# A change to a kernel

A Trainium2 kernel in raw Bass. Each change is traced through the code before it is run; then its result is given, and at the end why.

## The inputs

From the reference program:

~~~python
D_MODEL = 1024
BATCH = 1
SEQ = 1024
DEPTH = 1
HEAD_DIM = 64
N_ATT_HEADS = 6
N_KV_GROUPS = 2
ATT_WIDTH = N_ATT_HEADS * HEAD_DIM
KV_WIDTH = N_KV_GROUPS * HEAD_DIM
N_IDX_HEADS = 8
IDX_DIM = 32
TOPK_MAX = 256
Q_BLOCK = 128
CONV_CHANNELS = 384
SHORT_CONV_K = 3
N_CROSS_HEADS = 4
CROSS_WIDTH = N_CROSS_HEADS * HEAD_DIM
MEM_LEN = 256
N_BRANCHES = 3
D_FF = 2816
FFN_CONV_K = 3
ROPE_THETA = 500000.0
ROPE_FRACTION = 4
NORM_EPS = 1e-6
PROJ_SIZES = (ATT_WIDTH, KV_WIDTH, KV_WIDTH, N_IDX_HEADS * IDX_DIM, IDX_DIM, N_IDX_HEADS,
              3 * CONV_CHANNELS, CROSS_WIDTH, N_BRANCHES * D_MODEL)
PROJ_WIDTH = sum(PROJ_SIZES)
N_MIXERS = 2
N_MEM = 256
MEM_HEADS = 4
MEM_HD = 64
SB_HEADS = 12
SB_HD = 64
SB_BLOCK = 128
HG_HEADS = 6
HG_DK = 128
HG_DV = 128
HG_CHUNK = 64
D_FF_2 = 4 * D_MODEL
D_MIX = SB_HEADS * SB_HD + MEM_HEADS * MEM_HD
SB_PROJ = 3 * SB_HEADS * SB_HD + MEM_HEADS * MEM_HD
N_LAYERS_A = (DEPTH + N_MIXERS - 1) // N_MIXERS
LN_EPS = 1e-5
def setup_inputs(seed=0):
    out = dict(first_inputs(seed))
    for name, value in second_inputs(seed + 1).items():
        if name != "x":
            out[name + "_2"] = value
    return out
def setup_inputs(seed=0):
    import zlib
    import numpy as np
    out = dict(_drawn_inputs(seed))
    spreads = {}
    factors = {'b_gate': 8.0, 'g_mem': 8.0, 'g_ffn': 4.074, 'g_final': 2.702, 'ln_ffn_b_2': 2.782}
    for name, (base, spread) in spreads.items():
        noise = np.random.default_rng([zlib.crc32(name.encode()), seed]).standard_normal(out[name].shape)
        drawn = base * np.exp(spread * noise) if base else spread * noise
        out[name] = __import__('jax').numpy.asarray(drawn.astype(out[name].dtype))
    for name, factor in factors.items():
        out[name] = (out[name] * factor).astype(out[name].dtype)
    return out
~~~

## The kernel

This version passes the check below. Parts that the changes do not touch are left out, as marked.

~~~python
from contextlib import ExitStack
import numpy as np
import concourse.bass as bass
from concourse import mybir
F32 = mybir.dt.float32
F32R = mybir.dt.float32r
ACT = mybir.ActivationFunctionType
ALU = mybir.AluOpType
AX = mybir.AxisListType
P = 128
S = 1024
D = 1024
KB = D // P
TB = S // P
MEM = 256
HD = 64
ATT_H, GROUPS = 6, 2
IDX_H, IDX_D = 8, 32
TOPK = 256
# ... lines 20 to 26 left out
SCALE = HD ** -0.5
IDX_SCALE = (IDX_H * IDX_D) ** -0.5
NEG = -1e30
TAKEN = -3e38
# ... lines 31 to 42 left out
T_FF = T_WO + KB
FULL, REST = FB // FG, FB % FG
# ... lines 45 to 54 left out
FF_USES = 2 * FG + KB
U_KV2 = T_FF + FULL * FF_USES
# ... lines 57 to 63 left out
for _name, _n in (("g_mix", KB), ("g_mem", KB), ("g_ffn", KB), ("g_final", KB), ("ln1_g", KB),
                  ("ln1_b", KB), ("ln2_g", KB), ("ln2_b", KB), ("b_gate", 3 * KB), ("taps_short", 9),
                  ("pick_wi", IDX_H), ("taps_ff", 6 * FB)):
    SMALL[_name] = _at
# ... lines 68 to 75 stand in the diff
HEAD_STEPS = 12
PAIR_STEPS = 2 * HEAD_STEPS
STICK_STEPS = SB_H * HEAD_STEPS
TURN_LAG, PV_LAG = 6, 8
# ... lines 80 to 87 left out
    for _n in range(24):
# ... lines 89 to 98 left out
def score_at(i):
    return P * (i * (i + 1) // 2)
# ... lines 101 to 104 left out
def build(nc, io, out):
    with ExitStack() as ctx:
        base = (nc.sbuf_base + 31) // 32 * 32
        def at(name, shape, dtype, kib):
            return nc.alloc_sbuf_tensor_at(name, shape, dtype, offset=base + int(kib * 1024))
        def sem(name):
            return ctx.enter_context(nc.semaphore(name))
        def pair(name):
            return [sem(f"{name}{s}") for s in range(2)]
# ... lines 114 to 118 left out
        T = at("T", [P, 4, S], F32, 88)
        mats = {name: at(name, [P, P], F32, 104 + 0.5 * n) for n, name in enumerate(MATRICES)}
        ident, ones = mats["ident"], mats["ones"]
# ... lines 122 to 125 left out
        Y0 = 112
        k_f = at("k_f", [P, S], F32, Y0)
        q_f = at("q_f", [P, 3, S], F32, Y0 + 4)
        v_f = at("v_f", [P, TB, P], F32, Y0 + 16)
        score = at("score", [P, score_at(TB)], F32, Y0 + 20)
# ... lines 131 to 145 left out
        qi_hi, qi_lo = (at(n, [P, 2, IDX_S], F32R, 88 + 6 * m) for m, n in enumerate(("qi_hi", "qi_lo")))
        ki_hi, ki_lo = (at(n, [P, S], F32R, Y0 + 98 + 4 * m) for m, n in enumerate(("ki_hi", "ki_lo")))
        stack_in = at("stack_in", [P, 4 * STACK], F32, Y0 + 36)
        stack_mats = at("stack_mats", [P, 4, STACK], F32R, Y0 + 106)
        ki_stack = at("ki_stack", [P, S], F32R, Y0 + 46)
        qi_stack = at("qi_stack", [P, IDX_H, IDX_S], F32R, Y0 + 50)
        yc_hi = at("yc_hi", [P, 3, S], F32R, Y0 + 74)
# ... lines 153 to 161 stand in the diff
        qc2_f = at("qc2_f", [P, 2, S], F32, Y0 + 38)
        y2_f = at("y2_f", [P, KB, S], F32, Y0 + 38)
        qs_hi, qs_lo, ks = (at(n, [P, 3, S], F32R, Y0 + 12 * m) for m, n in enumerate(("qs_hi", "qs_lo", "ks")))
# ... lines 165 to 169 left out
        out_low = at("out_low", [HD, 2, 512], F32, Y0 + 104)
        stay = [at(f"stay{n}", [P, 512], F32, kib) for n, kib in enumerate((96, 98, 100, 102, 107, Y0 + 36, Y0 + 108))]
# ... lines 172 to 175 left out
        row_max, neg_max = tiny[:, 0:8], tiny[:, 8:16]
        row_sum, inv_sum = tiny[:, 16:24], tiny[:, 24:32]
# ... lines 178 to 181 left out
        dense = ctx.enter_context(nc.psum_tensor("dense", [P, 2, S], F32))
        side = ctx.enter_context(nc.psum_tensor("side", [P, 2, S], F32))
        weights_loaded = [sem(f"weights_loaded{r}") for r in range(RAW)]
        weights_rounded, weights_split = sem("weights_rounded"), sem("weights_split")
        tile_done, first_done = sem("tile_done"), sem("first_of_two_done")
        sums_free = pair("sums_free")
        consts_in, tables_in, x_back, out_stored = sem("consts_in"), sem("tables_in"), sem("x_back"), sem("out_stored")
        x_loaded = [sem(f"x_loaded{c}") for c in range(4)]
        mem_loaded, mem2_loaded = sem("mem_loaded"), sem("mem2_loaded")
        met = {e: sem(f"met_{e}") for e in ("pe", "act", "dve")}
        squares, added, summed = sem("squares_ready"), sem("squares_added"), sem("residuals_summed")
        sum_ready, own_ready = sem("sum_ready"), sem("own_sums_ready")
        std_ready, diag_ready, spread_ready = sem("std_ready"), sem("diagonals_ready"), sem("spread_ready")
        scaled, shifted = sem("scaled_ready"), sem("shifted_ready")
        centred, mean_ready = sem("centred_ready"), sem("mean_ready")
        parts = {n: (sem(n + "_rounded"), sem(n + "_split")) for n in (
            "h", "mem", "ym", "yc", "ya", "merged", "h2", "hidden", "x2", "mem2", "y2", "x3", "hidden2")}
        yc_ready = sem("conv_out_ready")
        turned, roped, turn_free = sem("proj_turned"), sem("proj_rotated"), pair("turn_free")
        idx_round, idx_split, stacked, stack_copied = (sem("index_rounded"), sem("index_split"), sem("index_stacked"),
                                                       sem("index_stack_copied"))
        idx_ready, rel_ready, rel_used = sem("index_products"), sem("relu_ready"), sem("relu_used")
# ... lines 204 to 209 stand in the diff
        att_sums, att_free, merged_sum = sem("att_out_ready"), pair("att_out_free"), sem("merged_ready")
        tap_ready, taps_done, acted = sem("first_tap_ready"), sem("taps_done"), sem("hidden_gate_ready")
        product_ready, squared = sem("hidden_product_ready"), sem("hidden_squared")
        v_copied, v_turned, v_rounded, v_split = (sem("stick_values_copied"), sem("stick_values_turned"),
                                                  sem("stick_values_rounded"), sem("stick_values_split"))
        half_done = sem("stick_half_done")
        q_rounded, q_split, k_rounded, k_split = (sem("stick_q_rounded"), sem("stick_q_split"), sem("stick_k_rounded"),
                                                  sem("stick_k_split"))
        z_ready, stay_ready, scanned, w_ready = (sem("z_ready"), sem("stay_ready"), sem("stay_scanned"),
                                                 sem("stick_weights_ready"))
        w_turned, w_round, w_split = sem("stick_weights_turned"), sem("stick_weights_rounded"), sem("stick_weights_split")
        pv_done, low_ready, y_copied = sem("stick_pv_done"), sem("stick_low_parts_ready"), sem("stick_heads_copied")
        x_spilled, x_returned = sem("x_spilled"), [sem(f"x_returned{n}") for n in range(2)]
        spill_gate = nc.dram_tensor("spill_gate", [KB, P, S], F32).ap()
# ... lines 224 to 229 stand in the diff
            return side[:, 0, 512 * (m % 2) + c0:512 * (m % 2) + 512]
        def z_bank(n):
            return side[:, 1, 512 * (n % 2):512 * (n % 2) + chunk(n)[5]]
        def project_bank(p, c, half):
            return dense[:, 1 if p == 0 and c == 1 else 0, 512 * half:512 * half + 512]
# ... lines 235 to 242 left out
        def meet(eng, me, count):
            count[0] += 1
            eng.drain().then_inc(met[me], 1)
            for other in met:
                if other != me:
                    eng.wait_ge(met[other], count[0])
# ... lines 249 to 273 left out
        def _(pool):
            def split(t, r, loads):
                pool.wait_ge(weights_loaded[r], loads)
                pool.tensor_tensor(w_hi[:, r % 2, :], raw[:, r, :], zero[:, 0:1].broadcast_to([P, D]), ALU.add).then_inc(weights_rounded, 1)
# ... lines 278 to 281 left out
            pool.drain()
# ... lines 283 to 298 left out
            def split_part(t, part):
# ... lines 300 to 311 left out
                done = pool.tensor_tensor(w_lo[:, t % 2, half], raw[:, t % RAW, half], w_hi[:, t % 2, half].bitcast(F32),
                                          ALU.subtract)
                if part == 3:
                    done.then_inc(weights_split, 1)
            def stick_steps():
                for n in range(STICK_STEPS):
                    w, width = weights_of(n), chunk(n)[5]
                    pool.wait_ge(scanned, n + 1)
                    pool.tensor_tensor(w[:, 0:width - 1], w[:, 0:width - 1], stay[n % STRIPS][:, 1:width], ALU.mult
                                       ).then_inc(w_ready, 1)
                    if n in SPLIT_W:
# ... lines 323 to 328 stand in the diff
                pool.tensor_tensor(ya_lo[:, :, cols], ya_f[:, :, cols], ya_hi[:, :, cols].bitcast(F32), ALU.subtract
                                   ).then_inc(parts["ya"][1], 1)
            split_tiles(T_ATT + 2, T_KV2)
            for t in range(T_KV2, T_KV2 + 4):
                pool.wait_ge(weights_rounded, t + 1)
                pool.tensor_tensor(w_lo[:, t % 2, :], raw[:, t % RAW, :], w_hi[:, t % 2, :].bitcast(F32), ALU.subtract
# ... lines 335 to 339 left out
        def _(pe):
            met_n, norm_n = [0], {"sq": 0, "added": 0, "summed": 0, "diag": 0}
# ... lines 342 to 358 left out
            def tile(t, u, hi=a_hi, lo=a_lo, blocks=KB, width=S, at_block=0, ready=None, i=0, per=(0, 0),
# ... lines 360 to 364 left out
                product(t % 2, halves(dense, s, width), hi, lo, blocks, at_block, ready).then_inc(done, 1)
# ... lines 366 to 428 left out
            for t in range(T_KI, T_MEM):
# ... lines 430 to 435 left out
                if t == 2:
# ... lines 437 to 444 left out
                    for b in range(TB):
                        last = pe.matmul(side[:, 0, b * IDX_H:b * IDX_H + IDX_H], T[:, 0, b * P:b * P + P],
                                         small[:, SMALL["pick_wi"]:SMALL["pick_wi"] + IDX_H], start=True, stop=True,
                                         skip_group_check=True)
# ... lines 449 to 492 left out
            def probs_turn(n, n0, blocks):
                pe.wait_ge(lg_p, n0 + n + 1)
                if n >= 2:
                    pe.wait_ge(lg_oc, n0 + n - 1)
                for b in range(blocks):
                    last = pe.transpose(dense[:, n % 2, b * P:b * P + P], T[:, n % 2, b * P:b * P + P], ident[:, :])
                last.then_inc(lg_t, 1)
            def memory(u_kv, qc, n0):
                emptied(pe, u_kv + 2)
                emptied(pe, u_kv + 3)
                for mt in range(2):
                    for j in range(2):
                        last = pe.transpose(side[:, 0, mt * MEM + j * P:mt * MEM + j * P + P],
                                            vm_t[:, j, mt * P:mt * P + P], ident[:, :])
                last.then_inc(mturned, 1)
                meet(pe, "pe", met_n)
                for n in range(TB + 2):
                    if n < TB:
                        if n >= 2:
                            pe.wait_ge(lg_exp, n0 + n - 1)
                        for h in range(4):
                            o = 512 * (h % 2) + MEM * (h // 2)
                            r = slice(HD * (h % 2), HD * (h % 2) + HD)
                            last = pe.matmul(side[:, n % 2, o:o + MEM], qc[r, h // 2, n * P:n * P + P], km_f[r, h // 2, :],
                                             start=h < 2, stop=True, skip_group_check=True)
                        last.then_inc(lg_ready, 1)
                    if 1 <= n <= TB:
                        probs_turn(n - 1, n0, KB)
                    if n >= 2:
                        b = n - 2
                        pe.wait_ge(lg_tc, n0 + b + 1)
                        for h in range(4):
                            q = 2 * (h % 2) + h // 2
                            for mt in range(2):
                                last = pe.matmul(dense[:, b % 2, h * P:h * P + P], vm_f[:, mt, h // 2 * P:h // 2 * P + P],
                                                 T[:, 2 + b % 2, (2 * q + mt) * P:(2 * q + mt) * P + P],
                                                 start=h == 0 and mt == 0, stop=mt == 1, skip_group_check=True)
                        last.then_inc(lg_o, 1)
                meet(pe, "pe", met_n)
# ... lines 532 to 534 left out
            def gate_blocks(i):
                for j in range(2):
                    for c in range(4):
# ... lines 538 to 540 left out
                        else:
                            if isinstance(i, int) and j == 0:
                                pe.wait_ge(parts["yc"][1], 3)
                                pe.wait_ge(parts["ym"][1], 2)
                            tile(t, t, hi=yc_hi, lo=yc_lo, blocks=3, i=i, per=(8, 8), done=first_done)
                            if not isinstance(i, int):
                                pe.wait_ge(branch_free[j], i)
# ... lines 548 to 574 stand in the diff
                t = T_ATT + n
                tile(t, t, hi=ya_hi, lo=ya_lo, blocks=3, done=first_done)
                if n >= 2:
                    pe.wait_ge(att_free[n % 2], n // 2)
                product(t % 2, halves(side, n % 2), ya_hi, ya_lo, 3, at_block=3).then_inc(tile_done, 1)
            for n in range(KB):
                if n == 0:
                    two_tiles(T_WO, T_WO, parts["merged"][1], lag=4)
# ... lines 583 to 610 left out
            h2 = parts["h2"][1]
            hidden = parts["hidden"][1]
            repeat(pe, FULL, feed(T_FF, T_FF, 2 * FG, hidden, FG, (FF_TILES, FF_USES), h2, 0))
            for n in range(4):
                tile(T_KV2 + n, U_KV2 + n, hi=m_hi, lo=m_lo, width=MEM, ready=parts["mem2"][1] if n == 0 else None)
            feed(T_REST, U_REST, 2 * REST, hidden, REST, (0, 0), None, FULL * FG)(0)
            rms()
# ... lines 618 to 624 stand in the diff
                    if half == 0:
                        pe.wait_ge(weights_split, t + 1)
                    if c == 0 and p:
                        pe.wait_ge(v_split, 2 * p - 1 + half)
# ... lines 629 to 632 left out
                o, x = project_bank(p, c, half), slice(512 * half, 512 * half + 512)
# ... lines 634 to 646 left out
            def scores(n):
# ... lines 648 to 660 left out
                pe.matmul(z, qs_lo[:, s, q], ks[:, s, k], start=False, stop=True, skip_group_check=True).then_inc(z_ready, 1)
# ... lines 662 to 670 left out
            def values(u):
                head, kind, b = u // HEAD_STEPS, u % HEAD_STEPS // 4, 3 - u % 4
                c0, kb = P * b if kind < 2 else 0, b + 4 * (kind == 1)
                first = u % 4 == 0 and kind < 2
# ... lines 675 to 681 left out
                pe.matmul(o, sv[:, head % 3, kb, :], wt_lo[:, u % 2, c0:512], start=False, stop=group_end(u) is not None,
                          skip_group_check=True).then_inc(pv_done, 1)
# ... lines 684 to 713 left out
        def _(act):
            met_n, norm_n = [0], {"added": 0, "own": 0, "scaled": 0}
# ... lines 716 to 762 left out
            for t in range(2):
                act.activation(qi_hi[:, t, :], qi_f[:, t, TOPK:S], ACT.Copy).then_inc(idx_round, 1)
            for n in range(IDX_H + 1):
                act.wait_ge(stacked, n + 1)
                act.activation(ki_stack[0:STACK, :] if n == 0 else qi_stack[0:STACK, n - 1, :],
                               side[0:STACK, n % 2, 0:S if n == 0 else IDX_S], ACT.Copy).then_inc(stack_copied, 1)
            for n in range(IDX_STEPS):
# ... lines 770 to 773 left out
                act.activation(T[:, n % 2, 0:P * (i + 1)], side[:, n % 2, 0:P * (i + 1)], ACT.Relu).then_inc(rel_ready, 1)
# ... lines 775 to 777 left out
            def memory(yf, y0, n0):
                meet(act, "act", met_n)
                for n in range(TB + 2):
                    if n < TB:
                        act.wait_ge(lg_max, n0 + n + 1)
                        if n >= 2:
                            act.wait_ge(lg_t, n0 + n - 1)
                        for q in range(4):
                            e = 4 * (n % 2) + q
                            last = act.activation(T[:, n % 2, q * MEM:q * MEM + MEM], side[:, n % 2, q * MEM:q * MEM + MEM],
                                                  ACT.Exp, bias=neg_max[:, e:e + 1], scale=SCALE,
                                                  accum_out=row_sum[:, e:e + 1])
                        last.then_inc(lg_exp, 1)
                    if 1 <= n <= TB:
                        copy_turned(n - 1, n0, S)
                    if n >= 2:
                        b = n - 2
                        act.wait_ge(lg_o, n0 + b + 1)
                        heads = dense[:, b % 2, 0:512].rearrange("p (j e q) -> p j e q", j=2, e=2)
                        for e in range(2):
                            r = slice(HD * e, HD * e + HD)
                            last = act.activation(yf[r, y0:y0 + 2, b * P:b * P + P], heads[r, :, e, :], ACT.Copy)
                        last.then_inc(lg_oc, 1)
            def copy_turned(n, n0, width):
                act.wait_ge(lg_t, n0 + n + 1)
                if n >= 2:
                    act.wait_ge(lg_o, n0 + n - 1)
                act.activation(T[:, 2 + n % 2, 0:width], dense[:, n % 2, 0:width], ACT.Copy).then_inc(lg_tc, 1)
            memory(ym_f, 0, 0)
            act.drain()
# ... lines 808 to 813 stand in the diff
                if j:
                    act.wait_ge(conv_used, j)
                act.activation(T[:, 0, :], dense[:, t % 2, :], ACT.Copy).then_inc(sums_free[t % 2], 1)
                act.wait_ge(yc_ready, j + 1)
                act.activation(yc_hi[:, j, :], T[:, 2, :], ACT.Copy).then_inc(parts["yc"][0], 1)
            def gate_blocks(i):
                first = isinstance(i, int)
                for j in range(2):
                    t = T_GATE + 4 * j
                    for c in range(3):
                        b = SMALL["b_gate"] + 3 * j + c
                        act.activation(bias_now[:, :], small[:, b:b + 1] if first else small[:, bass.ds(i * 6 + b, 1)], ACT.Copy)
                        act.drain()
# ... lines 827 to 834 left out
                        act.drain()
                        if c == 0:
                            act.dma_start(spill_gate[bass.ds(i * 2 + j, 1)].rearrange("a p s -> p (a s)")
                                          if not first else spill_gate[j], T[:, j, :]).then_inc(gate_spilled[j], 16)
                    act.wait_ge(part_ready, i * 2 + (j + 1))
                    act.dma_start(spill_part[bass.ds(i * 2 + j, 1)].rearrange("a p s -> p (a s)")
                                  if not first else spill_part[j], gates[:, 2 * j, :]).then_inc(part_spilled[j], 16)
# ... lines 842 to 845 left out
            meet(act, "act", met_n)
            def fetch(j):
                act.dma_start(back[:, 2 * (j % 2), :], spill_gate[j]).then_inc(fetched[j % 2], 16)
# ... lines 849 to 873 stand in the diff
                    fetch(j + 2)
                act.activation(a_hi[:, j, :], T[:, j % 2, :], ACT.Copy).then_inc(parts["merged"][0], 1)
                if j in (KB // 2 - 2, KB - 2):
                    half = slice(0, KB // 2) if j < KB // 2 else slice(KB // 2, KB)
# ... lines 878 to 882 left out
            act.activation(m_hi[:, :, :], m_in[:, :, :], ACT.Copy).then_inc(parts["mem2"][0], 1)
            def gated(i, t0, n_f, f0, per):
                cols = SMALL["taps_ff"] + 6 * f0
                act.drain()
                act.activation(taps_act[:, 0:6 * n_f], small[:, bass.ds(i * (6 * FG) + cols, 6 * n_f)]
                               if not isinstance(i, int) else small[:, cols:cols + 6 * n_f], ACT.Copy)
                act.drain()
                for f in range(n_f):
                    for c in range(2):
# ... lines 892 to 895 left out
                        if f >= 2 or not isinstance(i, int) or f0:
                            act.wait_ge(parts["hidden"][1] if c == 0 else product_ready, i * FG + (f0 + f - 1))
                        act.activation(T[:, slot, :], dense[:, u % 2, :], ACT.Copy,
                                       scale=taps_act[:, 6 * f + 3 * c + 2:6 * f + 3 * c + 3]).then_inc(tap_ready, 1)
# ... lines 900 to 902 left out
                    act.activation(b_hi[:, f, :], T[:, 2 * (f % 2), :], ACT.Copy).then_inc(parts["hidden"][0], 1)
            gu = [T_FF]
            repeat(act, FULL, lambda i: gated(i, T_FF, FG, 0, FF_TILES))
            for n in range(5):
                if n < 4:
# ... lines 908 to 911 left out
                    act.activation(w_hi[:, t % 2, :], raw[:, t % RAW, :], ACT.Copy).then_inc(weights_rounded, 1)
                if n:
                    memory_copy(T_KV2 + n - 1, U_KV2 + n - 1, n - 1, None)
# ... lines 915 to 917 left out
            root(TB, EPS_RMS)
            round_scaled(a_hi, lambda k: x_res[:, k, :], "x2")
            for n in range(2):
# ... lines 921 to 927 stand in the diff
                src, x = project_bank(p, 0, half), slice(512 * half, 512 * half + 512)
                if half:
                    act.wait_ge(tile_done, T_SB + 3 * p + 1)
                else:
                    act.wait_ge(half_done, 3 * p + 1)
                for e in range(2):
                    if 2 * p + e >= 3:
                        act.wait_ge(z_ready, HEAD_STEPS * (2 * p + e - 2))
                    for d in range(2):
                        last = act.activation(qs_hi[HD * d:HD * d + HD, (2 * p + e) % 3, x], src[HD * e:HD * e + HD, :], ACT.Copy,
                                              scale=SCALE)
# ... lines 939 to 949 left out
            def copy_values(p, half):
# ... lines 951 to 954 left out
                act.activation(sv_t[:, 512 * half:512 * half + 512], project_bank(p, 2, half), ACT.Copy).then_inc(v_copied, 1)
# ... lines 956 to 1016 left out
        def _(dve):
            met_n, norm_n = [0], {"sum": 0, "std": 0, "shift": 0, "sq": 0, "added": 0, "summed": 0, "centred": 0}
# ... lines 1019 to 1125 left out
            for n in range(IDX_STEPS):
                i, h = TOPK // P + n // IDX_H, n % IDX_H
                w = P * (i + 1)
                sc = score[:, score_at(i):score_at(i) + w]
                dve.wait_ge(rel_ready, n + 1)
                if h == 0:
                    dve.tensor_scalar(sc, T[:, n % 2, 0:w], wi_f[:, i, h:h + 1], None, ALU.mult).then_inc(rel_used, 1)
                else:
                    dve.drain()
                    dve.scalar_tensor_tensor(sc, T[:, n % 2, 0:w], wi_f[:, i, h:h + 1], sc, ALU.mult, ALU.add
                                             ).then_inc(rel_used, 1)
            dve.drain()
# ... lines 1138 to 1140 left out
            dve.drain()
            def topk_round():
                for i in range(TOPK // P, TB):
                    dve.max(best[:, i - TOPK // P, :], score[:, score_at(i):score_at(i + 1)])
                dve.drain()
                for i in range(TOPK // P, TB):
                    sc = score[:, score_at(i):score_at(i + 1)]
                    dve.match_replace(sc, best[:, i - TOPK // P, :], sc, TAKEN)
                dve.drain()
            def memory(n0, layer):
                dve.wait_ge(mturned, layer + 1)
                dve.tensor_copy(vm_f[:, :, :], side[:, 0, 0:512].rearrange("p (m d) -> p m d", m=2))
                meet(dve, "dve", met_n)
                for n in range(TB):
                    e = 4 * (n % 2)
                    dve.wait_ge(lg_ready, n0 + n + 1)
                    dve.tensor_reduce(row_max[:, e:e + 4], side[:, n % 2, :].rearrange("p (q m) -> p q m", q=4), AX.X,
                                      ALU.max)
                    dve.drain()
                    dve.tensor_scalar(neg_max[:, e:e + 4], row_max[:, e:e + 4], -SCALE, None, ALU.mult
                                      ).then_inc(lg_max, 1)
                    dve.wait_ge(lg_exp, n0 + n + 1)
                    dve.reciprocal(inv_sum[:, e:e + 4], row_sum[:, e:e + 4])
                    dve.drain()
                    for q in range(4):
                        pq = T[:, n % 2, q * MEM:q * MEM + MEM]
                        last = dve.tensor_scalar(pq, pq, inv_sum[:, e + q:e + q + 1], None, ALU.mult)
                    last.then_inc(lg_p, 1)
            memory(0, 0)
# ... lines 1170 to 1175 stand in the diff
                    topk_round()
                emptied(dve, t)
                dve.wait_ge(tile_done, t + 2)
                dve.tensor_tensor(T[:, 1, :], dense[:, (t + 1) % 2, :], T[:, 0, :], ALU.mult
                                  ).then_inc(sums_free[(t + 1) % 2], 1)
                dve.drain().then_inc(conv_used, 1)
                dve.tensor_scalar(T[:, 2, :], T[:, 1, :], par("taps_short", 3 * j + 2), None, ALU.mult)
                for d in (1, 2):
                    dve.drain()
                    dve.scalar_tensor_tensor(T[:, 2, d:S], T[:, 1, 0:S - d], par("taps_short", 3 * j + 2 - d), T[:, 2, d:S],
                                             ALU.mult, ALU.add)
                dve.drain()
# ... lines 1188 to 1190 left out
                dve.drain().then_inc(yc_ready, 1)
                low((yc_hi[:, j, :], yc_lo[:, j, :]), j, T[:, 2, :], "yc", j + 1)
            def gate_blocks(i):
                for j in range(2):
# ... lines 1195 to 1201 left out
                    dve.tensor_tensor(g1, dense[:, (t + 3) % 2, :], g1, ALU.mult).then_inc(sums_free[(t + 3) % 2], 1)
                    dve.wait_ge(tile_done, i * 8 + (t + 4))
                    dve.tensor_tensor(g2, side[:, j, :], g2, ALU.mult).then_inc(branch_free[j], 1)
# ... lines 1205 to 1229 stand in the diff
                    t, m = T_ATT + j // 2, j // 2
                    src = dense[:, t % 2, :] if j % 2 == 0 else side[:, m % 2, :]
                    if j >= 2:
                        dve.wait_ge(parts["merged"][1], j - 1)
# ... lines 1234 to 1240 left out
                    dve.drain()
# ... lines 1242 to 1258 left out
            dve.wait_ge(parts["mem2"][0], 1)
            for k in range(KB):
                dve.tensor_tensor(m_lo[:, k, :], m_in[:, k, :], m_hi[:, k, :].bitcast(F32), ALU.subtract
                                  ).then_inc(parts["mem2"][1], 1)
# ... lines 1263 to 1277 left out
            def gated(i, t0, u0, n_f, f0, per, n0, behind=None):
                cols = SMALL["taps_ff"] + 6 * f0
                dve.drain()
                dve.tensor_copy(taps_dve[:, 0:6 * n_f], small[:, bass.ds(i * (6 * FG) + cols, 6 * n_f)]
                                if not isinstance(i, int) else small[:, cols:cols + 6 * n_f])
                dve.drain()
                for f in range(n_f):
                    for c in range(2):
                        u, slot = u0 + 2 * f + c, 2 * (f % 2) + c
                        dve.wait_ge(tap_ready, i * (2 * FG) + (2 * (f0 + f) + c + 1))
                        for d in (1, 2):
# ... lines 1289 to 1291 left out
                            if d == 1:
                                dve.drain()
                        last.then_inc(sums_free[u % 2], 1)
                        dve.drain().then_inc(taps_done, 1)
                    g, v = T[:, 2 * (f % 2), :], T[:, 2 * (f % 2) + 1, :]
                    dve.wait_ge(acted, i * FG + (f0 + f + 1))
                    dve.tensor_tensor(g, g, v, ALU.mult).then_inc(product_ready, 1)
                    dve.wait_ge(parts["hidden"][0], i * FG + (f0 + f + 1))
                    dve.tensor_tensor(b_lo[:, f, :], g, b_hi[:, f, :].bitcast(F32), ALU.subtract
                                      ).then_inc(parts["hidden"][1], 1)
                down(i, t0 + 2 * n_f, u0 + 2 * n_f, per, n0, behind)
            repeat(dve, FULL, lambda i: gated(i, T_FF, T_FF, FG, 0, FF_TILES, 12))
            gated(0, T_REST, U_REST, REST, FULL * FG, 0, 12 + FULL * KB // 2, behind=lambda n: add_square(n - 1))
# ... lines 1305 to 1311 stand in the diff
            dve.drain()
            def take_q(p, half):
                src, x = project_bank(p, 0, half), slice(512 * half, 512 * half + 512)
                dve.wait_ge(q_rounded, 2 * p + half + 1)
                for e in range(2):
                    r, s = slice(HD * e, HD * e + HD), (2 * p + e) % 3
                    for d in range(2):
                        last = dve.scalar_tensor_tensor(qs_lo[HD * d:HD * d + HD, s, x], src[r, :], SCALE,
                                                        qs_hi[r, s, x].bitcast(F32), ALU.mult, ALU.subtract)
# ... lines 1321 to 1347 left out
            for n in range(STICK_STEPS + PV_LAG + 1):
                e = n - PV_LAG - 1
                if e >= 0 and group_end(e) is not None:
                    head, th = group_end(e) // 2, group_end(e) % 2
                    dve.wait_ge(low_ready, group_end(e) + 1)
                    dve.tensor_tensor(y2_f[HD * (head % 2):HD * (head % 2) + HD, head // 2, 512 * th:512 * th + 512],
                                      out_bank(th)[0:HD, :], out_low[:, th, :], ALU.add).then_inc(y_copied, 1)
# ... lines 1355 to 1440 left out
        at = 0
# ... lines 1442 to 1519 left out
    same, to = r[:, None] % IDX_D == np.arange(STACK)[None, :] % IDX_D, np.arange(STACK)[None, :] // IDX_D
    c["stack_mats"] = np.concatenate([same * np.isin(to, g) for g in ((0, 1), (2,), (0, 2), (1,))], axis=1)
    tab = np.zeros((P, 4, S), np.float32)
    for n, half in ((0, 4), (2, 8)):
# ... lines 1524 to 1563 left out
~~~

## The check

Each version is built for the chip and then run in the instruction-level simulator with its race detector on. The run must end, and the outputs must be finite and agree with the reference within bounds. A version can fail by a data race, a semaphore race, a deadlock, NaN or inf, wrong values, a read of memory that it has not written, or a refusal by the build. The simulator fills memory that was never written with NaN and refuses most reads of bytes that still belong to an earlier tile. The race detector takes semaphore waits and drains, with what follows from them, as order. Queue order serves between TensorE's matmuls and transposes, except in the row-tile case below; on another engine it does not order a compute instruction's write after an earlier compute instruction's read, whatever the distance. It also counts as data races, when nothing orders them, two engines on one PSUM bank and 32-partition quadrant, reads included; two matmuls from different row tiles of one tiling mode into one bank and quadrant; and two Pool instructions in which different Q7 cores both read or both write the same 16 partitions, the cores being counted from each operand's start partition. A wait on an engine's compute instruction covers its earlier compute instructions. Most reads of SBUF or PSUM bytes last written under another tensor's name are refused, padding included.

## Change 1, to the kernel above

~~~diff
--- before.py
+++ after.py
@@ -68,8 +68,19 @@
     _at += _n
 SMALL_N = _at
 IDX_STEPS = (TB - TOPK // P) * IDX_H
-DSA_PLAN = [(i, h) for i in range(TB) for h in range(ATT_H)]
+DSA_PLAN = [(i, g) for i in range(TB) for g in range(GROUPS)]
 DSA_STEPS = len(DSA_PLAN)
+REP = ATT_H // GROUPS
+DSA_KEYS = [(s, kb) for s, (i, g) in enumerate(DSA_PLAN) for kb in range(i + 1)]
+DSA_X0 = [DSA_KEYS.index((s, 0)) for s in range(DSA_STEPS)] + [len(DSA_KEYS)]
+DSA_LEAD, DSA_LAG = 3, 2
+def bound_at(s, j):
+    first, last = DSA_X0[s - 2] - 1, DSA_X0[s - 1] - 2
+    return first + (last - first) * j // (REP - 1)
+BOUND_AT = {}
+for _n in range(REP * DSA_LEAD, REP * DSA_STEPS):
+    BOUND_AT.setdefault(bound_at(_n // REP, _n % REP), []).append(_n)
+DUP_AT = {bound_at(s, 0) - 1: s for s in range(DSA_LEAD + 1, DSA_STEPS)}
 IDX_S = S - TOPK
 STACK = 3 * IDX_D
 MATRICES = ("ident", "ones", "swap_att", "swap_idx", "rep_ki", "rep_swap_ki", "causal_q", "strict_q")
@@ -153,9 +164,19 @@
         yc_lo = at("yc_lo", [P, 3, S], F32R, Y0 + 86)
         gates = at("gates", [P, 4, S], F32, Y0 + 38)
         ya_f = at("ya_f", [P, 3, S], F32, Y0 + 38)
-        ya_hi = at("ya_hi", [P, 3, S], F32R, Y0 + 50)
-        ya_lo = at("ya_lo", [P, 3, S], F32R, Y0 + 62)
-        back = at("back", [P, 4, S], F32, Y0 + 74)
+        ya_hi = at("ya_hi", [P, 3, S], F32R, Y0 + 58)
+        ya_lo = at("ya_lo", [P, 3, S], F32R, Y0 + 70)
+        back = at("back", [P, 4, S], F32, Y0 + 82)
+        k_stack = at("k_stack", [P, GROUPS, S], F32R, Y0 + 98)
+        v_ones = [at(f"v_ones{g}", [P, TB, P], F32, Y0 + (54, 106)[g]) for g in range(GROUPS)]
+        mask_r = at("mask_r", [P, score_at(TB)], F32R, Y0 + 20)
+        att_w = at("att_weights", [P, 4, REP * P], F32, 24)
+        qd_hi, qd_lo = (at(n, [P, 4, REP, P], F32R, 30 + 6 * m) for m, n in enumerate(("qd_hi", "qd_lo")))
+        masked_out = at("masked_logits", [P, 2, S], F32, 42)
+        ident3 = at("ident3", [P, REP, P], F32R, 50)
+        bound_row = at("bound_row", [1, 2, REP * P], F32R, 52)
+        one_row = at("one_row", [1, P], F32R, 55)
+        att_inv = at("att_inverse", [HD, 2, REP * P], F32, 56)
         x_res = at("x_res", [P, KB, S], F32, Y0)
         b_hi = at("b_hi", [P, FG, S], F32R, Y0 + 38)
         b_lo = at("b_lo", [P, FG, S], F32R, Y0 + 54)
@@ -204,6 +225,12 @@
         mturned = sem("mem_values_turned")
         lg_ready, lg_max, lg_exp, lg_p = sem("logits_ready"), sem("row_max_ready"), sem("exp_ready"), sem("probs_ready")
         lg_t, lg_tc, lg_o, lg_oc = (sem("probs_turned"), sem("probs_copied"), sem("heads_ready"), sem("heads_copied"))
+        kv_round, kv_split, picked, masked = sem("kv_rounded"), sem("kv_split"), sem("keys_picked"), sem("masks_ready")
+        dup_round, dup_split = sem("queries_rounded"), sem("queries_split")
+        d_ready, d_max, d_neg = sem("bound_logits_ready"), sem("row_bound_ready"), sem("bounds_negated")
+        d_row, d_rowc = sem("bound_rows_turned"), sem("bound_rows_copied")
+        d_logits, d_exp, d_out = sem("att_logits_ready"), sem("att_weights_ready"), sem("att_values_done")
+        d_inv, d_copied = sem("att_inverse_ready"), sem("att_heads_copied")
         conv_used = sem("conv_gate_used")
         part_ready, branch_free = sem("partial_ready"), pair("branch_free")
         gate_spilled, part_spilled, fetched = pair("gate_spilled"), pair("partial_spilled"), pair("fetched")
@@ -224,6 +251,14 @@
         spill_x = nc.dram_tensor("spill_x", [P, KB, S], F32).ap()
         spill_part = nc.dram_tensor("spill_part", [KB, P, S], F32).ap()
         block = ctx.enter_context(nc.Block())
+        def att_logit_bank(x):
+            return dense[:, 0, 512 * (x % 2):512 * (x % 2) + REP * P]
+        def att_out_bank(s):
+            return dense[:, 1, 512 * (s % 2):512 * (s % 2) + REP * P]
+        def bound_bank(s):
+            return side[0:1, (REP * s + REP - 1) % 2, 0:REP * P]
+        def group_rows(g):
+            return slice(HD * g, HD * g + HD)
         def out_bank(kind, c0=0):
             return dense[:, 1, 512 * (kind > 0) + c0:512 * (kind > 0) + 512]
         def turn_bank(m, c0=0):
@@ -323,6 +358,10 @@
                         t, part = SPLIT_W[n]
                         split_part(T_SB + t, part)
             split_tiles(RAW, T_ATT + 2)
+            pool.wait_ge(picked, 1)
+            for i in range(TOPK // P, TB):
+                sc = slice(score_at(i), score_at(i + 1))
+                pool.tensor_scalar(mask_r[:, sc], score[:, sc], TAKEN / 2, NEG, ALU.is_gt, ALU.mult).then_inc(masked, 1)
             for i in range(TB):
                 cols = slice(i * P, i * P + P)
                 pool.wait_ge(parts["ya"][0], i + 1)
@@ -548,27 +587,57 @@
                             product(t % 2, halves(side, j), ym_hi, ym_lo, 2, at_block=3).then_inc(tile_done, 1)
             repeat(pe, 4, gate_blocks)
             meet(pe, "pe", met_n)
-            for n in range(DSA_STEPS + 2):
-                if n < DSA_STEPS:
-                    i, h = DSA_PLAN[n]
-                    r = slice(HD * (h // 3), HD * (h // 3) + HD)
-                    if n >= 2:
-                        pe.wait_ge(lg_max, TB + n - 1)
-                    for c in range(0, P * (i + 1), 512):
-                        e = min(P * (i + 1), c + 512)
-                        last = pe.matmul(side[:, n % 2, c:e], q_f[r, h % 3, i * P:i * P + P], k_f[r, c:e], start=True,
-                                         stop=True)
-                    last.then_inc(lg_ready, 1)
-                if 1 <= n <= DSA_STEPS:
-                    probs_turn(n - 1, TB, DSA_PLAN[n - 1][0] + 1)
+            pe.wait_ge(kv_split, GROUPS)
+            def bound_logits(n):
+                s, j = n // REP, n % REP
+                i, g = DSA_PLAN[s]
+                pe.wait_ge(dup_split, s + 1)
                 if n >= 2:
-                    b = n - 2
-                    i = DSA_PLAN[b][0]
-                    pe.wait_ge(lg_tc, TB + b + 1)
-                    for kb in range(i + 1):
-                        last = pe.matmul(dense[:, b % 2, 0:P], v_f[:, kb, :], T[:, 2 + b % 2, kb * P:kb * P + P],
-                                         start=kb == 0, stop=kb == i)
-                    last.then_inc(lg_o, 1)
+                    pe.wait_ge(d_max, n - 1)
+                if n >= REP + 1 and j == 1:
+                    pe.wait_ge(d_rowc, s)
+                for c in range(0, P * (i + 1), 512):
+                    e = min(P * (i + 1), c + 512)
+                    last = pe.matmul(side[:, n % 2, c:e], qd_hi[:, s % 4, j, :], k_stack[:, g, c:e], start=True, stop=True)
+                last.then_inc(d_ready, 1)
+                if j == REP - 1:
+                    pe.wait_ge(d_neg, s + 1)
+                    for h in range(REP):
+                        e = REP * (s % 2) + h
+                        last = pe.matmul(bound_bank(s)[:, h * P:h * P + P], neg_max[:, e:e + 1], ident[:, :], start=True,
+                                         stop=True, skip_group_check=True)
+                    last.then_inc(d_row, 1)
+            def att_logits(x):
+                s, kb = DSA_KEYS[x]
+                i, g = DSA_PLAN[s]
+                keys = slice(kb * P, kb * P + P)
+                if kb == 0:
+                    pe.wait_ge(d_rowc, s + 1)
+                    pe.wait_ge(masked, max(0, i - 1) + 1)
+                if x >= 2:
+                    pe.wait_ge(d_exp, x - 1)
+                o = att_logit_bank(x)
+                pe.matmul(o, k_stack[:, g, keys], qd_hi[:, s % 4, :, :], start=True, stop=False)
+                pe.matmul(o, k_stack[:, g, keys], qd_lo[:, s % 4, :, :], start=False, stop=False)
+                pe.matmul(o, mask_r[:, score_at(i) + kb * P:score_at(i) + kb * P + P], ident3[:, :, :], start=False, stop=False)
+                pe.matmul(o, one_row[:, :], bound_row[:, s % 2, :], start=False, stop=True).then_inc(d_logits, 1)
+            def att_values(x):
+                s, kb = DSA_KEYS[x]
+                i, g = DSA_PLAN[s]
+                if kb == 0 and s >= 2:
+                    pe.wait_ge(d_copied, s - 1)
+                pe.wait_ge(d_exp, x + 1)
+                pe.matmul(att_out_bank(s), v_ones[g][:, kb, :], att_w[:, x % 4, :], start=kb == 0, stop=kb == i
+                          ).then_inc(d_out, 1)
+            for n in range(REP * DSA_LEAD):
+                bound_logits(n)
+            for x in range(len(DSA_KEYS) + DSA_LAG):
+                if x < len(DSA_KEYS):
+                    att_logits(x)
+                for n in BOUND_AT.get(x, ()):
+                    bound_logits(n)
+                if x >= DSA_LAG:
+                    att_values(x - DSA_LAG)
             meet(pe, "pe", met_n)
             pe.wait_ge(parts["ya"][1], TB)
             for n in range(KB // 2):
@@ -618,7 +687,7 @@
             two_tiles(T_MEM2, U_MEM2, parts["x2"][1])
             emptied(pe, U_MEM2)
             emptied(pe, U_MEM2 + 1)
-            memory(U_KV2, qc2_f, TB + DSA_STEPS)
+            memory(U_KV2, qc2_f, TB)
             def project(p, c, half, begin, end):
                 t = T_SB + 3 * p + c
                 if begin == 0:
@@ -808,6 +877,11 @@
             for k in range(2):
                 act.activation(ym_hi[:, k, :], ym_f[:, k, :], ACT.Copy).then_inc(parts["ym"][0], 1)
             meet(act, "act", met_n)
+            for g in range(GROUPS):
+                act.activation(k_stack[group_rows(g), g, :], k_f[group_rows(g), :], ACT.Copy).then_inc(kv_round, 1)
+            for g in range(GROUPS):
+                act.activation(v_ones[g][:, :, 0:HD], v_f[:, :, HD * g:HD * g + HD], ACT.Copy)
+                act.activation(v_ones[g][:, :, HD:P], v_f[:, :, HD * g:HD * g + HD], ACT.Copy, bias=1.0, scale=0.0)
             for j in range(3):
                 t = T_CONV + 3 * j
                 act.wait_ge(tile_done, t + 1)
@@ -849,25 +923,43 @@
                 act.dma_start(back[:, 2 * (j % 2) + 1, :], spill_part[j]).then_inc(fetched[j % 2], 16)
             fetch(0)
             fetch(1)
+            def att_high(i):
+                act.wait_ge(d_copied, GROUPS * (i + 1))
+                act.activation(ya_hi[:, :, i * P:i * P + P], ya_f[:, :, i * P:i * P + P], ACT.Copy).then_inc(parts["ya"][0], 1)
+            def round_queries(s):
+                i, g = DSA_PLAN[s]
+                if s >= 4:
+                    act.wait_ge(d_logits, DSA_X0[s - 3])
+                for half in (g, 1 - g):
+                    last = act.activation(qd_hi[group_rows(half), s % 4, :, :], q_f[group_rows(g), :, i * P:i * P + P], ACT.Copy)
+                last.then_inc(dup_round, 1)
+            def copy_bounds(s):
+                act.wait_ge(d_row, s + 1)
+                if s >= 2:
+                    act.wait_ge(d_logits, DSA_X0[s - 1])
+                act.activation(bound_row[:, s % 2, :], bound_bank(s), ACT.Copy).then_inc(d_rowc, 1)
+            for s in range(DSA_LEAD + 1):
+                round_queries(s)
+            for s in range(DSA_LEAD - 1):
+                copy_bounds(s)
+            for x in range(len(DSA_KEYS) + DSA_LAG + 1):
+                if x < len(DSA_KEYS):
+                    act.wait_ge(d_logits, x + 1)
+                    if x >= 4:
+                        act.wait_ge(d_out, x - 3)
+                    act.activation(att_w[:, x % 4, :], att_logit_bank(x), ACT.Exp, scale=SCALE).then_inc(d_exp, 1)
+                if x + 1 in DSA_X0[1:DSA_STEPS - 1]:
+                    copy_bounds(DSA_X0.index(x + 1) + 1)
+                if x in DUP_AT:
+                    round_queries(DUP_AT[x])
+                e = x - DSA_LAG - 1
+                if e >= 0 and e + 1 in DSA_X0:
+                    s = DSA_X0.index(e + 1) - 1
+                    if s % GROUPS == 1 and s > 1:
+                        att_high(s // GROUPS - 1)
+            att_high(TB - 1)
+            meet(act, "act", met_n)
             act.dma_start(m_in[:, :, :], io["mem2_t"]).then_inc(mem2_loaded, 16)
-            for n in range(DSA_STEPS + 2):
-                if n < DSA_STEPS:
-                    w, e = P * (DSA_PLAN[n][0] + 1), n % 8
-                    act.wait_ge(lg_max, TB + n + 1)
-                    act.activation(T[:, n % 2, 0:w], T[:, n % 2, 0:w], ACT.Exp, bias=neg_max[:, e:e + 1], scale=SCALE,
-                                   accum_out=row_sum[:, e:e + 1]).then_inc(lg_exp, 1)
-                if 1 <= n <= DSA_STEPS:
-                    copy_turned(n - 1, TB, P * (DSA_PLAN[n - 1][0] + 1))
-                if n >= 2:
-                    i, h = DSA_PLAN[n - 2]
-                    r = slice(HD * (h // 3), HD * (h // 3) + HD)
-                    act.wait_ge(lg_o, TB + n - 1)
-                    act.activation(ya_f[r, h % 3, i * P:i * P + P], dense[r, n % 2, 0:P], ACT.Copy).then_inc(lg_oc, 1)
-                    if h == ATT_H - 1:
-                        act.wait_ge(lg_oc, TB + n - 1)
-                        act.activation(ya_hi[:, :, i * P:i * P + P], ya_f[:, :, i * P:i * P + P], ACT.Copy
-                                       ).then_inc(parts["ya"][0], 1)
-            meet(act, "act", met_n)
             for j in range(KB):
                 act.wait_ge(merged_sum, j + 1)
                 if j + 2 < KB:
@@ -921,7 +1013,7 @@
                 memory_copy(T_MEM2 + n, U_MEM2 + n, 4 + n, qc2_f)
             act.wait_ge(parts["x2"][1], KB)
             act.dma_start(spill_x, x_res[:, :, :]).then_inc(x_spilled, 16)
-            memory(y2_f, 6, TB + DSA_STEPS)
+            memory(y2_f, 6, TB)
             act.wait_ge(x_spilled, 16)
             meet(act, "act", met_n)
             def take_q(p, half):
@@ -1170,6 +1262,12 @@
             for k in range(2):
                 low((ym_hi[:, k, :], ym_lo[:, k, :]), k, ym_f[:, k, :], "ym", k + 1)
             meet(dve, "dve", met_n)
+            for g in range(GROUPS):
+                dve.wait_ge(kv_round, g + 1)
+                dve.tensor_tensor(k_stack[group_rows(1 - g), g, :], k_f[group_rows(g), :],
+                                  k_stack[group_rows(g), g, :].bitcast(F32), ALU.subtract).then_inc(kv_split, 1)
+            dve.tensor_scalar(mask_r[:, 0:score_at(2)], score[:, 0:score_at(2)], NEG / 2, NEG, ALU.is_lt, ALU.mult
+                              ).then_inc(masked, 1)
             for j in range(3):
                 t = T_CONV + 3 * j
                 with dve.Fori(0, 3 if j == 2 else 2):
@@ -1205,25 +1303,52 @@
                     dve.drain()
                     dve.tensor_tensor(g1, g1, g2, ALU.add).then_inc(part_ready, 1)
             repeat(dve, 4, gate_blocks)
-            sc = score[:, score_at(2):score_at(TB)]
-            dve.tensor_scalar(sc, sc, TAKEN / 2, NEG, ALU.is_gt, ALU.mult)
+            dve.drain().then_inc(picked, 1)
             meet(dve, "dve", met_n)
-            for n in range(DSA_STEPS):
-                i, e = DSA_PLAN[n][0], n % 8
+            def split_queries(s):
+                i, g = DSA_PLAN[s]
+                dve.wait_ge(dup_round, s + 1)
+                for half in (g, 1 - g):
+                    last = dve.tensor_tensor(qd_lo[group_rows(half), s % 4, :, :], q_f[group_rows(g), :, i * P:i * P + P],
+                                             qd_hi[group_rows(g), s % 4, :, :].bitcast(F32), ALU.subtract)
+                last.then_inc(dup_split, 1)
+            def bound(n):
+                s, e = n // REP, REP * (n // REP % 2) + n % REP
+                i = DSA_PLAN[s][0]
                 w = P * (i + 1)
-                dve.wait_ge(lg_ready, TB + n + 1)
-                if n >= 2:
-                    dve.wait_ge(lg_t, TB + n - 1)
-                dve.tensor_tensor_reduce(out=T[:, n % 2, 0:w], in0=side[:, n % 2, 0:w],
+                dve.wait_ge(d_ready, n + 1)
+                dve.wait_ge(masked, max(0, i - 1) + 1)
+                dve.tensor_tensor_reduce(out=masked_out[:, n % 2, 0:w], in0=side[:, n % 2, 0:w],
                                          in1=score[:, score_at(i):score_at(i) + w], scale=1.0, scalar=TAKEN, op0=ALU.add,
-                                         op1=ALU.max, accum_out=row_max[:, e:e + 1])
-                dve.drain()
-                dve.tensor_scalar(neg_max[:, e:e + 1], row_max[:, e:e + 1], -SCALE, None, ALU.mult).then_inc(lg_max, 1)
-                dve.wait_ge(lg_exp, TB + n + 1)
-                dve.reciprocal(inv_sum[:, e:e + 1], row_sum[:, e:e + 1])
-                dve.drain()
-                dve.tensor_scalar(T[:, n % 2, 0:w], T[:, n % 2, 0:w], inv_sum[:, e:e + 1], None, ALU.mult
-                                  ).then_inc(lg_p, 1)
+                                         op1=ALU.max, accum_out=row_max[:, e:e + 1]).then_inc(d_max, 1)
+                if n % REP == REP - 1:
+                    e -= REP - 1
+                    dve.drain()
+                    if s >= 2:
+                        dve.wait_ge(d_row, s - 1)
+                    dve.tensor_scalar(neg_max[:, e:e + REP], row_max[:, e:e + REP], -1.0, None, ALU.mult).then_inc(d_neg, 1)
+            for n in range(REP):
+                dve.tensor_copy(ident3[:, n, :], ident[:, :])
+            dve.tensor_copy(one_row[:, :], ones[0:1, :])
+            for s in range(DSA_LEAD + 1):
+                split_queries(s)
+            for n in range(REP * DSA_LEAD):
+                bound(n)
+            for x in range(len(DSA_KEYS) + DSA_LAG + 1):
+                for n in BOUND_AT.get(x, ()):
+                    bound(n)
+                if x in DUP_AT:
+                    split_queries(DUP_AT[x])
+                e = x - DSA_LAG - 1
+                if e >= 0 and e + 1 in DSA_X0:
+                    s = DSA_X0.index(e + 1) - 1
+                    i, g = DSA_PLAN[s]
+                    dve.wait_ge(d_out, e + 1)
+                    dve.reciprocal(att_inv[:, s % 2, :], att_out_bank(s)[HD:P, :])
+                    dve.drain()
+                    dve.tensor_tensor(ya_f[group_rows(g), :, i * P:i * P + P],
+                                      att_out_bank(s)[0:HD, :].rearrange("p (j q) -> p j q", j=REP),
+                                      att_inv[:, s % 2, :].rearrange("p (j q) -> p j q", j=REP), ALU.mult).then_inc(d_copied, 1)
             meet(dve, "dve", met_n)
             for j in range(KB + 1):
                 if j < KB:
@@ -1305,7 +1430,7 @@
             add_square(KB - 1)
             inverse_std(TB)
             scale_all(lambda k: x_res[:, k, :], lambda k: x_res[:, k, :], "g_final", "x2", a_hi, a_lo, S)
-            memory(TB + DSA_STEPS, 1)
+            memory(TB, 1)
             meet(dve, "dve", met_n)
             for n, name in enumerate(("ident", "strict_q")):
                 dve.tensor_copy(stick_mats[:, n, :], mats[name][:, :])
~~~

### Trace

1. The hunks, in order.
- Constants: `DSA_PLAN` over (i, g), 16 steps; `REP` 3; `DSA_KEYS` 72 entries; `DSA_X0` = 0, 1, 2, 4, 6, 9, 12, 16, 20, 25, 30, 36, 42, 49, 56, 64, 72; `BOUND_AT`, `DUP_AT`.
- SBUF: `ya_hi`, `ya_lo`, `back` move; new `k_stack`, `v_ones`, `mask_r`, `att_w`, `qd_hi/lo`, `masked_out`, `ident3`, `bound_row`, `one_row`, `att_inv`.
- Fifteen new semaphores.
- PSUM helpers: logits in `dense[:, 0]`, outputs in `dense[:, 1]`, bounds in `side[0:1, ...]`.
- Pool: writes `mask_r` for i = 2..7.
- PE: attention loop replaced; second `memory` offset becomes `TB`.
- ACT: fills `k_stack` and `v_ones`, new loop, `mem2_t` load moved behind `meet`.
- DVE: low half of `k_stack`, `mask_r[:, 0:384]`, new loop.

2. Layout, KiB from Y0. `ya_f` 38–50, `v_ones0` 54–58, `ya_hi` 58–70, `ya_lo` 70–82, `back` 82–98, `k_stack` 98–106, `v_ones1` 106–110. `gates` covers 38–54 and `yc_hi/lo` 74–98, so the tensors filled early (`k_stack`, `v_ones`) miss both. The end, 112 + 110 = 222 KiB above `base`, stays under `stay` at Y0 + 108 plus 2 KiB, also 222. No growth. The low tensors run 24–30, 30–36, 36–42, 42–50, 50–51.5, 52–55, 55–55.5, 56–59, disjoint. What else lives at 24–59, and where `ym_f`, `ym_hi` and `ym_lo` live, is left out.

3. Does `mask_r` alias `score`? Both stand at Y0 + 20 with shape `[P, 4608]`: 4608 × 4 = 18432 bytes, the same bytes under two names. The old code masked in place under one name: `dve.tensor_scalar(sc, sc, TAKEN / 2, NEG, ...)`. The new writers are `dve.tensor_scalar(mask_r[:, 0:score_at(2)], score[...], ...)` and `pool.tensor_scalar(mask_r[:, sc], score[:, sc], ...)`. Each reads bytes last written as `score`, which is allowed, and leaves them last written as `mask_r`.

4. Who reads those bytes afterwards? `att_logits` reads `mask_r[...]`, the right name. `bound(n)` keeps `in1=score[:, score_at(i):score_at(i) + w]`. For n = 0: s = 0, i = 0, w = 128, columns 0–127. The line before it is `dve.wait_ge(masked, max(0, i - 1) + 1)`, a wait for 1, so the read comes after the DVE write under the name `mask_r`. No printed line writes these columns under `score` in between: `topk_round` touches i ≥ 2 only. The check refuses most reads of bytes last written under another tensor's name. This read is refused on every schedule that reaches it, and every later `bound` repeats it against Pool's writes.

5. Is `bound(0)` reached? It needs `d_ready` ≥ 1. PE waits `kv_split` ≥ 2 (two DVE increments, issued earlier) and `dup_split` ≥ 1. ACT runs `round_queries(0..3)` with no wait for s < 4; DVE runs `split_queries(0..3)` on `dup_round` 1..4. The matmul writes `side[:, 0, 0:128]` from `qd_hi[:, 0, 0, :]` and `k_stack[:, 0, 0:128]`, both halves written under their own names. Nothing blocks the path.

6. Earlier races? The ACT fill of `k_stack` and `v_ones` follows a `meet`, so the index-phase readers of `ki_hi/lo` (98–106), `stack_mats` (106) and `qi_stack` (50 upward) are drained. DVE reads `k_stack[group_rows(g), g]` behind `kv_round` g + 1 and writes the other 64 partitions. The DVE mask write is one in-place instruction, and the `match_replace` rounds touch other columns. Pool waits `picked`, raised by `dve.drain()` after the last `topk_round`. Its operands start at partition 0 with 128 partitions, and successive instructions use disjoint columns on the same cores. `ident3` and `one_row` are written before `split_queries(0)`, and PE's `dup_split` wait covers them.

7. Is `masked` ambiguous between DVE and Pool? DVE's increment precedes the drain that raises `picked`, and Pool increments only after waiting on `picked`. Value 1 is DVE's; value i is Pool's block i for i = 2..7, since block 2 gives 2 and block 7 gives 7. The wait `max(0, i - 1) + 1` equals 1, 1, 2, …, 7. The counts match. Pool first passes `split_tiles(RAW, T_ATT + 2)`, whose body is left out.

8. Operand legality. `split_queries` with `half = 1 - g` has both SBUF inputs at `group_rows(g)`, so they start together; only the output shifts by 64 partitions. The `k_stack` subtraction has the same form. The final `tensor_tensor` has one PSUM input and `att_inv` in SBUF, both from partition 0. Pool touches SBUF only. Logit matmuls write 384 columns inside one bank. The bound matmul has M = 1 from `neg_max[:, e:e + 1]`, with e ≤ 5 inside 8 columns. The four logit matmuls mix K = 128 with a K = 1 product into one bank; they differ in tiling mode, and the row-tile rule of the check concerns one mode. The printed lines show no refused operand.

9. Bound bank. `bound_bank(s)` uses side slot (3s + 2) % 2, the slot of n = 3s + 2. The three matmuls wait `d_neg` ≥ s + 1, which follows a drain behind the reduce of that n. They use `start=True` on disjoint columns; the Trainium skill, page PSUM — Partial Sum Buffer, states that this flag clears status bits and leaves data, so all three results survive. The slot's next writer is n = 3s + 4, with j = 1, guarded by `d_rowc` ≥ s + 1. ACT copies bounds 0 and 1 up front and bound 2 at x = 0, since `DSA_X0.index(1) + 1` = 2. For s = 3, `bound_at` gives x = 0; n = 10 waits `d_rowc` ≥ 3, which needs `d_logits` ≥ 1, issued before it. No cycle here.

10. Remaining reuse. `att_w[x % 4]` waits `d_out` ≥ x − 3; the logit bank waits `d_exp` ≥ x − 1; the output bank waits `d_copied` ≥ s − 1. `round_queries(4)` runs at `bound_at(4, 0) - 1` = 0 and waits `d_logits` ≥ 1, covering slot 0. `masked_out[:, 0]` is written at n = 0, 2, 4 with drains after n = 2 and 5; writes two apart without a drain, such as n = 0 and 2, come after the read of step 4. The last copy, s = 15, falls at e = 71, x = 74, inside the range of 75.

11. Removed counts. The `lg_*` semaphores lose 48 increments, and all three engines pass `TB` as the second offset. Consistent.

12. Weighing. The printed waits close the races and the counts traced, and no operand is plainly illegal. The certain fault is the `score` read in `bound(0)` of bytes last written as `mask_r`, met at the first DVE reduce of the new loop. A clash with the unprinted tensors at 24–59 KiB is possible but not shown. The forecast is a refused read of another tensor's bytes.

Verdict before the run: it reads memory that it has not written, or goes out of bounds (chance of passing: 14 in 100).

### Result

The version read memory that it had not written, or went out of bounds.

~~~text
RuntimeError: Attempt to read data for sbuf tensor score_69 (id: 26) accessed memory that's potentially conflicting with
  - mask_r_103 (line 120, 
~~~

## Trying a fix

Step 4 of the trace found this fault. The refused read is of `score_69`, the operand `in1` in `bound`; `mask_r_103` is the name under which `mask_r`'s writers left those bytes. Id 26 belongs to `score`, line 120 to the `mask_r` entry, where the message is cut. The repair must read under `mask_r`, viewed as F32.

~~~diff
--- before.py
+++ after.py
@@ -1320,5 +1320,5 @@
                 dve.wait_ge(masked, max(0, i - 1) + 1)
                 dve.tensor_tensor_reduce(out=masked_out[:, n % 2, 0:w], in0=side[:, n % 2, 0:w],
-                                         in1=score[:, score_at(i):score_at(i) + w], scale=1.0, scalar=TAKEN, op0=ALU.add,
+                                         in1=mask_r[:, score_at(i):score_at(i) + w].bitcast(F32), scale=1.0, scalar=TAKEN, op0=ALU.add,
                                          op1=ALU.max, accum_out=row_max[:, e:e + 1]).then_inc(d_max, 1)
                 if n % REP == REP - 1:
~~~

Each `bound` now reads the name its bytes were last written under, and the `masked` wait before it already covers the DVE and Pool writers. The remaining readers of `score`, the top-k rounds and the mask writers among them, run before their own columns change name. No count or address moves. The refusal stopped the run early, so the new loop is untested: an overlap with left-out tensors at 24 to 59 KiB or a hidden race is the main risk. A pass is more likely than not. Chance of passing: 70 in 100.

The patched version passed the check.

The run confirms that `mask_r` was the right name and that no second fault stood behind the refusal in this check; the patched version was not run on a chip. The patch only quiets the check: the same bytes are read at the same address behind the same `masked` wait, with the same values. It gives up no overlap and no part of the change. It is not the only possible place. Another place was not run, so "must" in the try above is too strong.

## Why change 1 failed

The check's own text gives the deciding rule: most reads of SBUF or PSUM bytes last written under another tensor's name are refused. The passing kernel had the same `in1=score[...]` operand, protected because the mask was written in place under its own name: `dve.tensor_scalar(sc, sc, TAKEN / 2, NEG, ...)`. By the code only the checker objects: the `masked` wait orders the read, and a chip would fetch the same mask values under either name (not run on a chip).

The trace in hindsight. Steps 3 and 4 decided it.

Two false details. Step 1 counts "Fifteen new semaphores"; the hunk declares sixteen. Step 4 says "every later `bound` repeats it against Pool's writes"; n = 1..11 (i = 0 and 1) read within columns 0–383, which DVE writes, and Pool's blocks are read only from n = 12. 

Step 10 left open whether `masked_out` writes two apart are ordered. They are: PE waits for `d_max` ≥ n − 1 before it issues `bound_logits(n)`, and `bound(n)` waits for `d_ready` ≥ n + 1, so the write of n = 2 comes after that of n = 0.

Steps 2 and 7 rested on left-out lines (tensors at 24–59 KiB, `split_tiles`), and step 8 assumed the K = 1 matmul differs in tiling mode. The patched version leaves all three as they were, which settles them for the check only.

To carry over. When a change declares a second tensor name over existing bytes and moves the writers to it, list every remaining read of the old name and check under which name its bytes were last written.
